# A change to a kernel

A Trainium2 kernel in raw Bass. Each change is traced through the code before it is run; then its result is given, and at the end why.

## The inputs

From the reference program:

~~~python
D_MODEL = 1024
BATCH = 1
SEQ = 128
DEPTH = 2
DEC_BATCH = 1
DEC_SEQ = 512
PAST_LEN = 128
GRID_W = 64
N_HEADS = 8
HEAD_DIM = 64
W_ATT = N_HEADS * HEAD_DIM
NA_ROWS = 8
NA_COLS = 16
NA_SPAN = 2 * NA_COLS
ROPE_BASE = 10000.0
Q_BLOCK = 128
W_CONV = 512
CONV_K = 31
W_POOL = 512
POOL_WINDOWS = (2, 4, 8, 16)
POOL_GROUP = W_POOL // len(POOL_WINDOWS)
W_SGU = 512
SGU_GROUPS = 4
SGU_GROUP_W = W_SGU // SGU_GROUPS
SGU_CHUNK = 128
N_BRANCH = 4
BRANCH_W = 512
N_EXPERTS = 16
EC_CAPACITY = 2
D_EXPERT = 1024
EPS = 1e-6
NEG_INF = -1e30
IN_SIZES = (W_ATT, W_ATT, W_ATT, 2 * W_CONV, W_POOL, W_SGU, W_SGU, N_BRANCH * D_MODEL)
D_IN = sum(IN_SIZES)
IN_SPLITS = tuple(int(s) for s in np.cumsum(IN_SIZES)[:-1])
kernel_name = "hybrid_diffusion_parallel_mixer_step"
_drawn_inputs = setup_inputs
def setup_inputs(seed: int = 0) -> dict:
    key = jax.random.key(seed)
    ks = iter(jax.random.split(key, 40))
    nrm = lambda shape, s: jax.random.normal(next(ks), shape, jnp.float32) * s
    D = D_MODEL
    return {
        'x_prompt': nrm((BATCH, SEQ, D), 1.0),
        'x_sample': nrm((DEC_BATCH, DEC_SEQ, D), 1.0),
        'cache_k': nrm((DEC_BATCH, DEPTH, N_HEADS, PAST_LEN, HEAD_DIM), 1.0),
        'cache_v': nrm((DEC_BATCH, DEPTH, N_HEADS, PAST_LEN, HEAD_DIM), 1.0),
        'c': nrm((DEC_BATCH, D), 1.0),
        'c_ctx': nrm((D,), 1.0),
        'w_ada': nrm((DEPTH, D, 6 * D), 0.5 * D ** -0.5),
        'b_ada': nrm((DEPTH, 6 * D), 0.02),
        'norm1_g': 1.0 + nrm((DEPTH, D), 0.02),
        'w_in': nrm((DEPTH, D, D_IN), D ** -0.5),
        'rpb': nrm((DEPTH, N_HEADS, 2 * NA_ROWS - 1, 2 * NA_COLS - 1), 0.1),
        'conv_w': nrm((DEPTH, CONV_K, W_CONV), CONV_K ** -0.5),
        'conv_b': nrm((DEPTH, W_CONV), 0.02),
        'conv_ln_g': 1.0 + nrm((DEPTH, W_CONV), 0.02),
        'conv_ln_b': nrm((DEPTH, W_CONV), 0.02),
        'pool_w': nrm((DEPTH, len(POOL_WINDOWS), POOL_GROUP, POOL_GROUP), POOL_GROUP ** -0.5),
        'pool_scale': 1.0 + nrm((DEPTH, W_POOL), 0.02),
        'sgu_ln_g': 1.0 + nrm((DEPTH, W_SGU), 0.02),
        'sgu_ln_b': nrm((DEPTH, W_SGU), 0.02),
        'sgu_w': nrm((DEPTH, SGU_GROUPS, SGU_CHUNK, SGU_CHUNK), SGU_CHUNK ** -0.5),
        'sgu_b': 1.0 + nrm((DEPTH, SGU_GROUPS, SGU_CHUNK), 0.02),
        'w_branch': nrm((DEPTH, N_BRANCH, BRANCH_W, D), BRANCH_W ** -0.5),
        'w_out': nrm((DEPTH, D, D), D ** -0.5),
        'norm2_g': 1.0 + nrm((DEPTH, D), 0.02),
        'w_router': nrm((DEPTH, D, N_EXPERTS), D ** -0.5),
        'w1': nrm((DEPTH, N_EXPERTS, D, D_EXPERT), D ** -0.5),
        'w3': nrm((DEPTH, N_EXPERTS, D, D_EXPERT), D ** -0.5),
        'w2': nrm((DEPTH, N_EXPERTS, D_EXPERT, D), D_EXPERT ** -0.5),
        'final_g': 1.0 + nrm((D,), 0.02),
    }
def setup_inputs(seed=0):
    import zlib
    import numpy as np
    out = dict(_drawn_inputs(seed))
    spreads = {}
    factors = {'cache_k': 3.915,
     'cache_v': 3.288,
     'norm1_g': 2.902,
     'rpb': 8.0,
     'conv_b': 7.116,
     'conv_ln_g': 8.0,
     'conv_ln_b': 21.395,
     'pool_scale': 8.0,
     'sgu_ln_g': 8.0,
     'sgu_ln_b': 8.0,
     'sgu_b': 8.0,
     'norm2_g': 6.863,
     'final_g': 7.448}
    for name, (base, spread) in spreads.items():
        noise = np.random.default_rng([zlib.crc32(name.encode()), seed]).standard_normal(out[name].shape)
        drawn = base * np.exp(spread * noise) if base else spread * noise
        out[name] = __import__('jax').numpy.asarray(drawn.astype(out[name].dtype))
    for name, factor in factors.items():
        out[name] = (out[name] * factor).astype(out[name].dtype)
    return out
~~~

## The kernel

This version passes the check below. Parts that the changes do not touch are left out, as marked.

~~~python
from contextlib import ExitStack
import numpy as np
import concourse.bass as bass
from concourse import mybir
F32 = mybir.dt.float32
U32 = mybir.dt.uint32
ALU = mybir.AluOpType
ACT = mybir.ActivationFunctionType
AX = mybir.AxisListType.X
P = 128
LAYERS = 2
D = 1024
KC = D // P
LAT, CTX = 512, 128
TOK = LAT + CTX
HALF = TOK // 2
TT = TOK // P
HEADS, HD = 8, 64
# ... lines 19 to 21 left out
BC = BW // P
# ... lines 23 to 29 left out
NE = 16
CAPL, CAPC = 2 * LAT // NE, 2 * CTX // NE
CAP = CAPL + CAPC
HALVES = 2 * NE
EPS = 1e-6
NEG = -1e30
SLOTS = 3
WIDE = 48
# ... lines 38 to 41 left out
PHASES = ("conv0", "conv1", "pool", "u", "v", "q", "k", "val")
# ... lines 43 to 47 left out
for _l in range(LAYERS):
    TILES.append([])
    for _name in PHASES:
        _n = ada_phase(_l, _name)
        TILES[_l] += [(_name, 0)] + ([("ada", _n)] if _n is not None else []) \
            + [(_name, _m) for _m in range(1, 5 if _name == "v" else 4)]
TILE_AT = [{_t: _n for _n, _t in enumerate(_tiles)} for _tiles in TILES]
MIX_ORDER = []
for _l in range(LAYERS):
    _order = [("ada", _n) for _n in range(ADA_EARLY[0])] if _l == 0 else []
    for _name in PHASES:
        _n = ada_phase(_l, _name)
        _order += [(_name, 0)] + ([("ada", _n)] if _n is not None else [])
    for _n in GATE_ORDER:
        _order += [("gate", 2 * _n), ("branch", _n), ("gate", 2 * _n + 1)]
    MIX_ORDER.append(_order + [("out", 0), ("out", 1)])
# ... lines 64 to 70 stand in the diff
    MIX_AT.append(_at)
    _at += len(MIX_ORDER[_l]) + (len(NEXT_ADA) if _l == 0 else 0)
    EXP_AT.append(_at)
    _at += EXP_BLOCKS * NE
BLOCK_AT = [{_b: MIX_AT[_l] + _n for _n, _b in enumerate(MIX_ORDER[_l])} for _l in range(LAYERS)]
for _n, _b in enumerate(NEXT_ADA):
    BLOCK_AT[1][_b] = EXP_AT[0] - len(NEXT_ADA) + _n
def tile_count(phase, m):
    return sum(name != "ada" for name, _ in TILES[0][:TILE_AT[0][phase, m] + 1])
def staged_before(l, n):
    return l * -(-(EXP_BLOCKS * NE - SLOTS - (n - SLOTS) % STAGES) // STAGES) + (n - SLOTS) // STAGES
# ... lines 82 to 86 left out
SQ_AT, ADD_AT, NORM_AT = {}, {}, {}
# ... lines 88 to 92 left out
    if _key[0] != "conv":
        NORM_AT[_key] = _norm
        _norm += 1
PER_LAYER = dict(
    x_stored=16, x_back=16, params_in=16, cache_in=32, ffn_zeroed=32, pads_zero=1,
    tile_done=33, conv_sig=8, conv_in=8, pool_in=8, u_ready=4, zv_ready=5, q_in=8, k_in=8, v_in=8,
    conv_summed=1, conv_mean=1, conv_centred=8, conv_var=1, conv_norm=6, conv_ready=4,
    pool_d=4, poolw_done=4, pool_ready=8, sgu_norm=5, sgu_mixed=4, sgu_ready=4, turned=8, roped=8,
    v_turned=5, v_tok=5, prob_pad=1, bias_built=24,
    s_done=20, s_ready=40, p_exp=40, p_norm=40, p_turned=40, pt_ready=40, o_done=20, o_ready=8,
# ... lines 103 to 109 stand in the diff
    for name, n in parts:
        out[name] = at
        at += n
    return out, at
PAR, NPAR = _layout([("b_ada", 48), ("g1", KC), ("g2", KC), ("conv_b", BC), ("conv_g", BC),
                     ("conv_beta", BC), ("pool_scale", BC), ("conv_w", BC * TAPS), ("router", KC * NE),
                     ("pool_w", BW), ("sgu_w", BW), ("sgu_g", BW), ("sgu_beta", BW), ("sgu_b", BW)])
CON, NCON = _layout([("cos", LAT), ("sin", LAT), ("ident", P), ("ones", P), ("perm", P),
                     ("mask", 3 * 32), ("edge", 4 * 2 * 8), ("final_g", KC)])
def group_major(ap):
# ... lines 120 to 122 left out
def step_kernel(nc, a):
    with ExitStack() as ctx:
        def sb(name, n):
            return ctx.enter_context(nc.sbuf_tensor(name, [P, n], F32))
        def sem(name):
            return ctx.enter_context(nc.semaphore(name))
# ... lines 129 to 132 left out
        region_b = sb("region_b", 3 * BC * TOK + BC * 656)
        region_r = sb("region_r", 7168)
# ... lines 135 to 138 left out
        rstd = sb("rstd", 656)
# ... lines 140 to 143 left out
        PS = [ctx.enter_context(nc.psum_tensor(f"ps{i}", [P, 2, 512], F32)) for i in range(4)]
# ... lines 145 to 156 left out
        br_att = region_b[:, 0:2560].rearrange("p (c t) -> p c t", c=BC)
        br_pool = region_b[:, 2560:5120].rearrange("p (c t) -> p c t", c=BC)
        br_sgu = region_b[:, 5120:7680].rearrange("p (c t) -> p c t", c=BC)
        br_conv = region_b[:, 7680:7680 + BC * 656].rearrange("p (c t) -> p c t", c=BC)
        YP = CPAD + LAT + CPAD + CTX + CPAD
        ypad = region_b[:, 0:BC * YP].rearrange("p (b t) -> p b t", b=BC)
        vT = br_att
        ada_row = region_x[:, 0:1024].rearrange("p (b n) -> p b n", b=2)
        ada_row_next = region_r[:, 6016:7040].rearrange("p (b n) -> p b n", b=2)
        mod_next = sig[:, 0:96].rearrange("p (c g) -> p c g", g=2)
        ada_part = small[:, 80:112].rearrange("p (m g c) -> p m g c", m=4, g=4)
        zp = region_r[:, 0:4 * PLEN].rearrange("p (c t) -> p c t", c=BC)
        zp_flat = region_r[:, 0:4 * PLEN]
        psum_a = region_r[:, 4 * PLEN:5 * PLEN]
        psum_b = region_r[:, 5 * PLEN:6 * PLEN]
# ... lines 172 to 174 left out
        k_rot = region_r[:, 0:2048].rearrange("p (c t) -> p c t", c=PAIRS)
        val = region_r[:, 2048:4608].rearrange("p (t c) -> p t c", t=TT)
        ck = region_r[:, 4608:5120].rearrange("p (c t) -> p c t", c=PAIRS)
        cv = region_r[:, 5120:5632]
        bias_m = region_r[:, 5632:7168].rearrange("p (b v s) -> p b v s", b=2, v=3)
        bias_w = rstd[:, 0:ROWS * WIDE].rearrange("p (r s) -> p r s", r=ROWS)
        prob = sq[:, 0:2 * 448].rearrange("p (b s) -> p b s", b=2)
        prob_t = [[sig[:, TOK + c * P:TOK + (c + 1) * P] for c in range(4)],
                  [sq[:, 896 + c * P:896 + (c + 1) * P] for c in range(3)] + [sig[:, TOK + 512:TOK + 640]]]
        gate = sig[:, 0:TOK]
        gv = region_x[:, 2560:5120].rearrange("p (t c) -> p t c", t=TT)
        mixed = region_x[:, 1920:2560]
        nmax, rsum, rinv = small[:, 0:2], small[:, 2:4], small[:, 4:6]
        stats6 = small[:, 8:38].rearrange("p (t s) -> p t s", t=TT)
        stats2 = small[:, 38:48].rearrange("p (t s) -> p t s", t=TT)
        vroot = small[:, 48:53]
        merged = region_x[:, :].rearrange("p (k t) -> p k t", k=KC)
# ... lines 192 to 197 stand in the diff
        xs = region_r[:, 0:KC * CAP].rearrange("p (k c) -> p k c", k=KC)
        HC = 4 * CAP
        sil = [region_r[:, 3200 + b * HC:3200 + (b + 1) * HC] for b in range(2)]
        xs_next = region_r[:, 3840:3840 + KC * CAP]
        act = region_r[:, 4608:4608 + KC * CAP].rearrange("p (f c) -> p f c", f=KC)
        yT = region_r[:, 5632:5632 + HC].rearrange("p (k c) -> p k c", k=4)
        logit_row = region_r[:, 2560:3200].rearrange("p (b t) -> p b t", b=2)
        affW = region_r[0:NE, 640:1280]
        best = region_r[0:NE, 1280:1280 + CAP]
        best_at = region_r[0:NE, 1408:1408 + CAP]
        aff = rstd[:, 0:80].rearrange("p (t e) -> p t e", t=TT)
# ... lines 209 to 221 stand in the diff
            tile_done conv_sig conv_in pool_in u_ready zv_ready q_in k_in v_in
            pads_zero conv_summed conv_mean conv_centred conv_var conv_norm conv_ready
            pool_d poolw_done pool_ready sgu_norm sgu_mixed sgu_ready turned roped
            v_turned v_tok prob_pad bias_built
            s_done s_ready p_exp p_norm p_turned pt_ready o_done o_ready
# ... lines 227 to 233 stand in the diff
        def linker(eng, own):
            n = {}
            def inc(ins, name=own, by=1):
                n[name] = n.get(name, 0) + by
                ins.then_inc(S[name], by)
                return n[name]
            def link(ins, name=own):
                eng.wait_ge(S[name], inc(ins, name))
            return link, inc
        def needs(eng, l):
            def need(name, n):
                eng.wait_ge(S[name], l * PER_LAYER[name] + n)
            return need
        @block.sync
        def _(sp):
# ... lines 249 to 255 left out
            for l in range(LAYERS):
                if l:
                    for half in range(2):
                        sp.wait_ge(S[f"ffn_in{half}"], 16 * l)
# ... lines 260 to 265 left out
                def load_stage(n):
# ... lines 267 to 269 left out
                    at = (n - SLOTS) % STAGES
                    sp.dma_start(stage[at], expert_block(n)).then_inc(stage_in[at], 16)
# ... lines 272 to 276 left out
                if l == 0:
                    for n, b in enumerate(NEXT_ADA):
# ... lines 279 to 284 left out
                for n in range(SLOTS + 3, EXP_BLOCKS * NE):
# ... lines 286 to 292 left out
        def _(pe):
# ... lines 294 to 305 left out
            def columns(split):
                return ((0, 0, HALF), (1, HALF, TOK)) if split == "half" else ((0, 0, LAT), (1, LAT, TOK))
# ... lines 308 to 311 left out
            def norm_sum(key):
                pe.wait_ge(S["square_used"], ADD_AT[key] + KC - 1)
                over_partitions(PS[2], rstd, columns("half"), S["norm_sum"])
# ... lines 315 to 317 left out
            def layer(l):
# ... lines 319 to 321 left out
                def evacuated(name, m):
# ... lines 323 to 325 left out
                    signal, each = {"pool": ("pool_in", 2), "u": ("u_ready", 1), "v": ("zv_ready", 1), "q": ("q_in", 2),
                                    "k": ("k_in", 2), "val": ("v_in", 2)}[name]
                    return signal, each * (m + 1)
# ... lines 329 to 338 left out
                def project(w, m, split):
                    ps = tile_slot()
                    for k in range(KC):
                        if tile[0] == 1:
                            h_chunk("in", l, k)
                        for b, t0, t1 in columns(split):
                            args = dict(start=k == 0, stop=k == KC - 1)
                            at = (ps[:, b, 0:t1 - t0], w[:, k, m * P:(m + 1) * P], h[:, k, t0:t1])
                            last = (pe.matmul if (k, b) == (KC - 1, 1) else mm)(*at, **args)
# ... lines 348 to 364 left out
                def ada_beside(phase, m):
                    n = ada_phase(l, phase)
                    if n is not None and m == 0:
                        ada_rows(l, n, tile_slot())
                    if n is not None and m == 1:
# ... lines 370 to 382 left out
                for phase, split in (("conv0", "group"), ("conv1", "group"), ("pool", "group"), ("u", "half")):
# ... lines 384 to 388 left out
                def conv_sum(done):
                    over_partitions(PS[3], rstd, ((0, 0, LAT), (1, CCTX, CLEN)), S[done])
# ... lines 391 to 457 left out
                def scores(u):
# ... lines 459 to 467 left out
                    if cb is None:
# ... lines 469 to 481 left out
                def turn_probs(u, hb):
# ... lines 483 to 485 left out
                    for i, (c0, _, _) in enumerate(key_chunks(units[u][1])):
                        last = pe.transpose(PS[2][:, 1, i * P:(i + 1) * P], prob[:, hb, c0:c0 + P], ident)
                    last.then_inc(S["p_turned"], 1)
                def weigh_values(u):
# ... lines 490 to 493 left out
                    if cb is None and m + 1 < PAIRS:
                        need("s_ready", 2 * u + 3)
                    chunks = key_chunks(cb)
                    for i, (_, n, src) in enumerate(chunks):
                        for hb in range(2):
                            rows, cols = slice(hb * HD, (hb + 1) * HD), slice((2 * m + hb) * HD, (2 * m + hb + 1) * HD)
                            out = PS[2][rows, 0, 384:512] if cb is None else PS[3][rows, 0, cb * P:(cb + 1) * P]
# ... lines 501 to 520 left out
                for o, n in enumerate(GATE_ORDER):
                    base = block_at["gate", 2 * n]
                    split = "group" if n == 1 else "half"
# ... lines 524 to 589 left out
                for k in range(KC):
                    h_chunk("mix", l, k)
                    at = PAR["router"] + k * NE
                    grp = slice(32 * (k % 4), 32 * (k % 4) + 32)
                    for b, t0, t1 in columns("half"):
                        last = (mm if (k, b) < (KC - 1, 1) else pe.matmul)(
                            PS[3][grp, b, 0:HALF], params[:, at:at + 32], h[:, k, t0:t1], start=k < 4, stop=k >= 4,
# ... lines 597 to 613 left out
                for t in range(TT):
                    last = pe.transpose(PS[2][0:NE, t // 4, (t % 4) * P:(t % 4 + 1) * P], aff[:, t, :], ident)
# ... lines 616 to 620 left out
                next_ada(("turn", 3))
                turn_h2(4)
                next_ada(("rows", 4), ("turn", 4), ("rows", 5), ("turn", 5))
                need("best_found", 1)
                pe.transpose(PS[3][0:CAP, 0, 0:NE], best, ident[0:NE, 0:NE])
                pe.transpose(PS[3][0:CAP, 0, NE:2 * NE], best_at, ident[0:NE, 0:NE]).then_inc(S["best_turned"], 1)
                a_ps, b_ps = PS[0][:, 0, 0:HC], PS[0][:, 1, 0:HC]
                y_ps, yt_ps = PS[1][:, 0, 0:HC], PS[3][:, 0, :]
                def turn(*args):
                    ins = pe.transpose(*args)
# ... lines 631 to 638 stand in the diff
                    last.then_inc(S["rows_turned"], 1)
                def turn_y(j):
                    need("y_copied", j + 2)
                    need("y_scaled", j + 2)
                    for k in range(4):
                        last = (pe.transpose if k == 3 else turn)(
                            yt_ps[0:CAP, k * P:(k + 1) * P], yT[:, k, :], ident)
                    last.then_inc(S["y_turned"], 1)
                def expert_block(n, turns, ps, moving, done):
                    w = weights(EXP_AT[l] + n, turns)
                    for m in range(4):
                        for k in range(KC):
                            for at in range(0, P, WCOLS):
                                z = (m, k, at) == (3, KC - 1, P - WCOLS)
                                ins = (pe.matmul if z else mm)(
                                    ps[at:at + WCOLS, m * CAP:(m + 1) * CAP],
                                    w[:, k, m * P + at:m * P + at + WCOLS], moving[:, k, :],
                                    start=k == 0, stop=k == KC - 1, tile_position=(0, at))
                    ins.then_inc(S[done], 1)
                    read(EXP_AT[l] + n)
                def expert_half(i, n, turns, second):
                    need("xs_ready", i + 1 if type(i) is not int or i else 2)
                    if type(i) is not int or i:
                        need("sil_ready", i)
# ... lines 663 to 669 stand in the diff
                    if second:
# ... lines 671 to 678 stand in the diff
                    expert_half(i, FIRST_BLOCKS, i - 2, True)
                for b in range(LAST_BLOCKS):
                    turn_y(HALVES - 3 + b)
                    need("act_ready", HALVES)
                    expert_block(FIRST_BLOCKS + LOOP_BLOCKS + b, 0, y_ps, act, "y_done")
                turn_y(HALVES - 1)
                need("xs_parked", HALVES)
                for k in range(KC):
                    if k % 4 == 0:
                        need(f"ffn_in{k // 4}", 16)
                    if k >= 2:
                        need("ffn_added", 2 * (k - 1))
                    for t in range(TT):
                        last = pe.transpose(PS[k % 2][:, t // 4, (t % 4) * P:(t % 4 + 1) * P],
                                            ffn_tok[:, t, k * P:(k + 1) * P], ident)
# ... lines 694 to 700 left out
        def _(sc):
# ... lines 702 to 706 left out
            def square(key, k, src, n):
                if k >= 3:
                    sc.wait_ge(S["square_used"], ADD_AT[key] + k - 2)
                dst = sq2[:, k % 2, 0:n] if k else rstd[:, 0:n]
# ... lines 711 to 714 left out
            def modulate(l, norm):
                at = KC * NORM_AT["mix" if norm else "in", l]
                sc.wait_ge(S["mod_ready"], 2 * l + norm + 1)
                for k in range(KC):
                    sc.wait_ge(S["xr_ready"], at + k + 1)
# ... lines 720 to 730 left out
            def layer(l):
# ... lines 732 to 735 left out
                def ada_between(phase, m):
                    n = ada_phase(l, phase)
                    if n is not None and m < 2:
# ... lines 739 to 743 left out
                if l == 0:
# ... lines 745 to 750 left out
                    root(1, rstd[:, 0:TOK])
# ... lines 752 to 760 left out
                for half in range(2):
                    sc.dma_start(a["ffn"][:, :, half * 512:(half + 1) * 512], zp_flat[:, 0:2560].rearrange("p (t d) -> p t d", t=TT))\
# ... lines 763 to 799 left out
                sc.activation(rstd[:, 0:CLEN], rstd[:, 0:CLEN], ACT.Sqrt).then_inc(S["root_ready"], 1)
# ... lines 801 to 828 left out
                def exp_scores(u, hb):
                    need("s_ready", 2 * u + hb + 1)
                    lo = 320 if units[u][1] is None else 64
# ... lines 832 to 880 left out
                root(3 * l + 3, rstd[:, 0:TOK])
# ... lines 882 to 894 left out
                sc.activation(affT[:, 0:LAT], PS[2][0:NE, 0, :], ACT.Copy).then_inc(S["aff_copied"], 1)
                sc.activation(affT[:, LAT:TOK], PS[2][0:NE, 1, 0:CTX], ACT.Copy).then_inc(S["aff_copied"], 1)
                def h_rows_out(t):
                    need("h2_turned", t + 1)
                    sc.activation(h_tok[:, t, :].rearrange("p (b d) -> p b d", b=2), PS[0][:, :, :],
                                  ACT.Copy).then_inc(S["h2_tok"], 1)
                    need("h2_tok", t + 1)
                    sc.dma_start(a["h_tok"][t * P:(t + 1) * P, :], h_tok[:, t, :]).then_inc(S["h2_stored"], 16)
# ... lines 903 to 907 left out
                    ada_rows_in(l + 1, 3, PS[1], ada_row_next)
                h_rows_out(2)
                h_rows_out(3)
                if l + 1 < LAYERS:
                    ada_parts_in(l + 1, 3, PS[1])
                h_rows_out(4)
                if l + 1 < LAYERS:
                    for n in range(4, ADA_EARLY[1]):
                        ada_rows_in(l + 1, n, PS[1], ada_row_next)
                        ada_parts_in(l + 1, n, PS[1])
                def scale_y(j):
# ... lines 919 to 925 stand in the diff
                sc.sem_inc(S["y_scaled"], 2)
                for i in range(HALVES):
                    need("a_done", i + 1)
                    if i >= 2:
                        need("act_ready", i // 2 * 2)
                    sc.activation(sil[i % 2], PS[0][:, 0, 0:HC], ACT.Silu).then_inc(S["sil_ready"], 1)
                    if i >= 3:
                        scale_y(i - 3)
                    n = (blocks_of(i)[2] or 0) + SLOTS
                    if SLOTS < n < EXP_BLOCKS * NE:
                        at, slot = (n - SLOTS) % STAGES, (EXP_AT[l] + n) % SLOTS
                        sc.wait_ge(stage_in[at], 16 * (staged_before(l, n) + 1))
                        sc.wait_ge(slot_used[slot], first_in_slot(EXP_AT[l] + n) + 1)
                        sc.activation(ring[:, slot * 4096:(slot + 1) * 4096], stage[at], ACT.Copy)\
                            .then_inc(slot_loaded[slot], 16)
# ... lines 941 to 948 stand in the diff
                    need("ffn_added", 2 * (k + 1))
                    square(("in", l + 1), k, x[:, k, :], TOK)
                root(3 * l + 4, rstd[:, 0:TOK])
            for l in range(LAYERS):
                layer(l)
        @block.vector
        def _(v):
            link, inc = linker(v, "dve_step")
            def add_square(key, k, n):
                v.wait_ge(S["squared"], SQ_AT[key] + k + 1)
                link(v.tensor_tensor(rstd[:, 0:n], rstd[:, 0:n], sq2[:, k % 2, 0:n], ALU.add), "square_used")
            def inverse_root(key, roots):
                v.wait_ge(S["norm_sum"], NORM_AT[key] + 1)
                inc(v.tensor_scalar(rstd[:, 0:TOK].rearrange("p (b t) -> p b t", b=2), PS[2][:, :, 0:HALF],
                                    1.0 / D, EPS, ALU.mult, ALU.add), "var_ready")
                v.wait_ge(S["root_ready"], roots)
                link(v.reciprocal(rstd[:, 0:TOK], rstd[:, 0:TOK]))
            def normalise(key, roots):
                inverse_root(key, roots)
                for k in range(KC):
                    v.tensor_tensor(h[:, k, :], x[:, k, :], rstd[:, 0:TOK], ALU.mult).then_inc(S["xr_ready"], 1)
            def modulation(l, norm, g, raw):
                n0, n1 = (0, 4 * ADA_EARLY[l]) if norm == 0 else (4 * ADA_EARLY[l], 48)
                v.wait_ge(S["mod_sum"], ADA_BLOCKS * l + n1 // 4)
                link(v.tensor_tensor(mod3[:, n0:n1, :], raw[:, n0:n1, :],
                                     par("b_ada", 48)[:, n0:n1].unsqueeze(2).broadcast_to([P, n1 - n0, 2]), ALU.add))
                link(v.scalar_tensor_tensor(msc[:, norm], mod3[:, 24 * norm + 8:24 * norm + 16, :], 1.0,
                                            par(g, KC).unsqueeze(2).broadcast_to([P, KC, 2]), ALU.add, ALU.mult),
                     "mod_ready")
            def layer(l):
# ... lines 979 to 997 left out
                for c in range(BC):
                    cw = par("conv_w", BC * TAPS)[:, c * TAPS:(c + 1) * TAPS]
                    yp, acc = ypad[:, c, :], br_conv[:, c, 0:CLEN]
                    link(v.tensor_scalar(acc, yp[:, 0:CLEN], cw[:, 0:1], par("conv_b", BC)[:, c:c + 1], ALU.mult, ALU.add))
                    for tap in range(1, TAPS):
                        if c < BC - 1 and tap == (TAPS - 1, TAPS // 2, TAPS // 3)[c]:
                            conv_input(c + 1)
                        link(v.scalar_tensor_tensor(acc, yp[:, tap:tap + CLEN], cw[:, tap:tap + 1], acc, ALU.mult, ALU.add))
                link(v.tensor_tensor(rstd[:, 0:CLEN], br_conv[:, 0, 0:CLEN], br_conv[:, 1, 0:CLEN], ALU.add))
                link(v.tensor_tensor(rstd[:, 0:CLEN], rstd[:, 0:CLEN], br_conv[:, 2, 0:CLEN], ALU.add))
                link(v.tensor_tensor(rstd[:, 0:CLEN], rstd[:, 0:CLEN], br_conv[:, 3, 0:CLEN], ALU.add), "conv_summed")
                need("conv_mean", 1)
                for c in range(BC):
                    for b, t0, t1 in ((0, 0, LAT), (1, CCTX, CLEN)):
                        v.scalar_tensor_tensor(br_conv[:, c, t0:t1], PS[3][:, b, 0:t1 - t0], -1.0 / BW,
                                               br_conv[:, c, t0:t1], ALU.mult, ALU.add).then_inc(S["conv_centred"], 1)
# ... lines 1014 to 1016 left out
                link(v.memset(rstd[:, LAT:CCTX], 1.0))
                for b, t0, t1 in ((0, 0, LAT), (1, CCTX, CLEN)):
                    link(v.tensor_scalar(rstd[:, t0:t1], PS[3][:, b, 0:t1 - t0], 1.0 / BW, EPS, ALU.mult, ALU.add),
                         "conv_norm")
                v.wait_ge(S["root_ready"], 4 * l + 2)
                link(v.reciprocal(rstd[:, 0:CLEN], rstd[:, 0:CLEN]))
                need("conv_centred", 2 * BC)
                for c in range(BC):
                    inc(v.tensor_tensor(br_conv[:, c, 0:CLEN], br_conv[:, c, 0:CLEN], rstd[:, 0:CLEN], ALU.mult),
# ... lines 1026 to 1030 left out
                link(v.tensor_scalar(vroot, stats2[:, :, 1], EPS, None, ALU.add), "var_ready")
                v.wait_ge(S["root_ready"], 4 * l + 3)
                link(v.reciprocal(vroot, vroot))
                for t in range(TT):
# ... lines 1035 to 1037 left out
                    link(v.tensor_tensor(gv[:, t, :], gv[:, t, :], par("sgu_beta", BW), ALU.add), "sgu_norm")
                def rope(n, src, dst, m, name):
# ... lines 1040 to 1043 left out
                    link(v.tensor_tensor(dst[:, m, :], dst[:, m, :], sig[:, 0:LAT], ALU.add), "roped")
# ... lines 1045 to 1052 left out
                def gate_tokens(g):
# ... lines 1054 to 1056 left out
                    link(v.tensor_tensor(mixed[:, 0:LAT].rearrange("p (t q) -> p t q", t=4),
                                         PS[3][:, 0, :].rearrange("p (t q) -> p t q", t=4),
                                         sb_row.unsqueeze(1).broadcast_to([P, 4, P]), ALU.add))
                    link(v.tensor_tensor(mixed[:, LAT:TOK], PS[3][:, 1, 0:CTX], sb_row, ALU.add))
# ... lines 1061 to 1063 left out
                def biased(u, hb):
# ... lines 1065 to 1069 left out
                    if cb is not None:
                        need("bias_built", 3 * (2 * m + hb + 1))
                        var = bias_m[:, hb, (0, 1, 1, 2)[cb], :]
                        link(v.tensor_tensor(pr[:, 64:320], ps[:, 0:256], var, ALU.add))
                    link(v.tensor_copy(pr[:, 320:448], ps[:, 256:384]))
                    lo = 320 if cb is None else 64
                    v.tensor_reduce(nmax[:, hb:hb + 1], pr[:, lo:448], AX, ALU.max, negate=True)\
                        .then_inc(S["s_ready"], 1)
                def normed(u, hb):
                    lo = 320 if units[u][1] is None else 64
# ... lines 1080 to 1105 left out
                for o, n in enumerate(GATE_ORDER):
                    for m in range(KC):
# ... lines 1108 to 1120 left out
                        if o:
                            link(v.tensor_tensor(merged[:, m, :], merged[:, m, :], gate, ALU.add), "br_used")
# ... lines 1123 to 1125 left out
                def add_gated(m, ps, gate):
                    for g, (b, t0, t1) in enumerate(((0, 0, LAT), (1, LAT, TOK))):
                        yield v.scalar_tensor_tensor(x[:, m, t0:t1], ps[:, b, 0:t1 - t0], mod3[:, gate + m, g:g + 1],
                                                     x[:, m, t0:t1], ALU.mult, ALU.add)
# ... lines 1130 to 1140 left out
                by_grp = PS[2][:, :, :].rearrange("p b n -> p (b n)")[:, 0:TOK]\
                    .rearrange("p (t g s) -> p t s g", t=TT, g=4)[:, :, 0:NE, :]
                link(v.tensor_reduce(aff, by_grp, AX, ALU.add))
                link(v.tensor_reduce(rt_max, aff, AX, ALU.max))
                link(v.tensor_tensor(aff, aff, rt_max.unsqueeze(2).broadcast_to([P, TT, NE]), ALU.subtract), "logit_sub")
                need("aff_exp", 1)
                link(v.tensor_reduce(rt_sum, aff, AX, ALU.add))
                link(v.reciprocal(rt_sum, rt_sum))
                link(v.tensor_tensor(aff, aff, rt_sum.unsqueeze(2).broadcast_to([P, TT, NE]), ALU.mult), "aff_ready")
                need("aff_copied", 2)
                link(v.tensor_copy(affW, affT))
                for c0, t0, t1, cap in ((0, 0, LAT, CAPL), (CAPL, LAT, TOK, CAPC)):
                    for c in range(c0, c0 + cap, 8):
                        link(v.max(best[:, c:c + 8], affW[:, t0:t1]))
                        link(v.max_index(best_raw[:, c:c + 8], best[:, c:c + 8], affW[:, t0:t1]))
                        if c + 8 < c0 + cap:
                            link(v.match_replace(affW[:, t0:t1], best[:, c:c + 8], affW[:, t0:t1], -1.0))
                link(v.tensor_copy(best_at[:, 0:CAPL], best_raw[:, 0:CAPL]))
                link(v.tensor_scalar(best_at[:, CAPL:CAP], best_raw[:, CAPL:CAP], float(LAT), None, ALU.add), "best_found")
                need("best_turned", 1)
# ... lines 1161 to 1166 stand in the diff
                    need("y_done", j + 1)
                    need("y_turned", j + 1)
                    v.tensor_copy(flat(yT), PS[1][:, 0, 0:HC]).then_inc(S["y_copied"], 1)
                def to_ring(m):
                    n = m + SLOTS
                    if n >= EXP_BLOCKS * NE:
                        return
                    at, slot = (n - SLOTS) % STAGES, (EXP_AT[l] + n) % SLOTS
                    v.wait_ge(stage_in[at], 16 * (staged_before(l, n) + 1))
                    v.wait_ge(slot_used[slot], first_in_slot(EXP_AT[l] + n) + 1)
                    v.tensor_copy(ring[:, slot * 4096:(slot + 1) * 4096], stage[at]).then_inc(slot_loaded[slot], 16)
                v.sem_inc(S["y_copied"], 1)
                for g in range(2):
                    need("rows_turned", g + 1)
                    v.tensor_copy(flat(xs)[:, g * HC:(g + 1) * HC], PS[2][:, g, 0:HC]).then_inc(S["xs_ready"], 1)
                for i in range(HALVES):
                    e, half = divmod(i, 2)
                    need("rows_turned", i + 3)
                    v.tensor_copy(xs_next[:, half * HC:(half + 1) * HC], PS[2][:, 0, 0:HC]).then_inc(S["xs_parked"], 1)
                    w1, w3, w2 = blocks_of(i)
                    to_ring(w1)
                    need("b_done", i + 1)
                    need("sil_ready", i + 1)
                    if half == 0:
                        inc(v.tensor_tensor(sil[0], PS[0][:, 1, 0:HC], sil[0], ALU.mult), "b_used")
                    elif e < NE - 1:
                        need("xs_parked", i + 1)
                        v.tensor_copy(flat(xs), xs_next).then_inc(S["xs_ready"], 2)
# ... lines 1195 to 1197 left out
                    if half:
                        link(v.tensor_tensor(flat(act)[:, HC:2 * HC], PS[0][:, 1, 0:HC], sil[1], ALU.mult), "b_used")
                        v.tensor_copy(flat(act)[:, 0:HC], sil[0]).then_inc(S["act_ready"], 2)
                for j in range(HALVES - 2, HALVES):
                    copy_y(j)
                for k in range(KC):
                    need("ffn_turned", k + 1)
                    for g, (b, t0, t1) in enumerate(((0, 0, LAT), (1, LAT, TOK))):
                        link(v.scalar_tensor_tensor(x[:, k, t0:t1], PS[k % 2][:, b, 0:t1 - t0], mod3[:, 40 + k, g:g + 1],
                                                    x[:, k, t0:t1], ALU.mult, ALU.add), "ffn_added")
# ... lines 1208 to 1219 left out
            for k in range(KC):
                v.scalar_tensor_tensor(h[:, k, :], x[:, k, :], con("final_g", KC)[:, k:k + 1], rstd[:, 0:TOK],
                                       ALU.mult, ALU.mult).then_inc(out_ready, 1)
        @block.gpsimd
        def _(g):
            g.wait_ge(start_in, 16 * 2)
            link, inc = linker(g, "pool_step")
            def ada_sum(l, n, raw):
                g.wait_ge(S["ada_part_in"], ADA_BLOCKS * l + n + 1)
                link(g.tensor_tensor(ada_part[:, :, 0:2, :], ada_part[:, :, 0:2, :], ada_part[:, :, 2:4, :], ALU.add),
                     "ada_half")
                g.tensor_tensor(raw[:, 4 * n:4 * n + 4, :], ada_part[:, :, 0, :], ada_part[:, :, 1, :],
                                ALU.add).then_inc(S["mod_sum"], 1)
            def modulate_context(l, norm):
                at = KC * NORM_AT["mix" if norm else "in", l]
                g.wait_ge(S["mod_ready"], 2 * l + norm + 1)
                for k in range(KC):
                    g.wait_ge(S["xr_ready"], at + k + 1)
                    g.tensor_scalar(h[:, k, LAT:TOK], h[:, k, LAT:TOK], msc[:, norm, k, 1:2],
                                    mod3[:, 24 * norm + k, 1:2], ALU.mult, ALU.add).then_inc(S["hc_ready"], 1)
            def layer(l):
# ... lines 1241 to 1248 stand in the diff
                first = ADA_EARLY[l] + 2
                early = sums.index(ADA_EARLY[l])
                for n in sums[:early]:
                    ada_sum(l, n, mod3)
                modulate_context(l, 0)
                for n in sums[early:sums.index(first)]:
                    ada_sum(l, n, mod3)
                for c in range(BC):
                    w = 2 << c
                    if c == 1:
# ... lines 1259 to 1262 left out
                    for d in range(c + 1):
                        dst = (psum_a, psum_b)[d % 2]
                        width -= 1 << d
                        link(g.tensor_tensor(dst[:, 0:width], src[:, 0:width], src[:, 1 << d:(1 << d) + width], ALU.add))
# ... lines 1267 to 1269 left out
                    for t0, n in ((0, LAT), (PCTX - PPAD, CTX)):
                        for e, at in enumerate((off + t0, off + t0 + n - 8)):
                            link(g.tensor_tensor(src[:, at:at + 8], src[:, at:at + 8], edge[:, e * 8:(e + 1) * 8], ALU.mult))
# ... lines 1273 to 1281 left out
                for head in range(HEADS):
# ... lines 1283 to 1288 left out
                    for var in range(3):
                        at = WIDE // 3 - 8 * var
                        g.tensor_tensor(
                            bias_m[:, head % 2, var, :].rearrange("p (g r j) -> p g r j", g=4, r=ROWS),
                            bias_w[:, :, at:at + 32].rearrange("p r (g j) -> p g r j", g=4),
                            mask[:, var, :].rearrange("p (g j) -> p g j", g=4).unsqueeze(2).broadcast_to([P, 4, ROWS, 8]),
                            ALU.add).then_inc(S["bias_built"], 1)
                if l + 1 < LAYERS:
                    ada_sum(l + 1, 0, mod_next)
                    ada_sum(l + 1, 1, mod_next)
                modulate_context(l, 1)
                if l + 1 < LAYERS:
                    for n in range(2, ADA_EARLY[l + 1]):
                        ada_sum(l + 1, n, mod_next)
# ... lines 1303 to 1327 stand in the diff
                    add_rows(j)
            for l in range(LAYERS):
                layer(l)
def span_start(cb):
    return min(max(cb * COLS - COLS // 2, 0), GRID_W - 2 * COLS)
def attention_units():
    return [(pair, cb) for pair in range(PAIRS) for cb in (0, 1, 2, 3, None)]
def key_chunks(cb):
    if cb is None:
        return [(320, P, 4)]
# ... lines 1338 to 1342 left out
def _constants():
    half, nf = HD // 2, HD // 4
# ... lines 1345 to 1349 left out
    for part, pos in ((0, tok // GRID_W), (1, tok % GRID_W)):
        ang = (pos[:, None].astype(np.float32) * inv[None, :]).astype(np.float32)
        for s in range(2):
            rows = slice(part * half + s * nf, part * half + (s + 1) * nf)
# ... lines 1354 to 1360 left out
    for var, cb in enumerate((0, 1, 3)):
# ... lines 1362 to 1385 left out
def kernel(**inputs):
# ... lines 1387 to 1392 left out
    conv = w_in[:, :, 1536:2560].reshape(L, D, 2, BC, P)[:, :, ::-1].transpose(0, 1, 3, 2, 4).reshape(L, D, 1024)
    parts = [conv, w_in[:, :, 2560:3072], w_in[:, :, 3072:3584], w_in[:, :, 3584:4096], w_in[:, :, 0:1536]]
    ada, into = _blocks(i["w_ada"]), _blocks(np.concatenate(parts, -1))
    at = {name: n for n, name in enumerate(PHASES)}
    gates = _blocks(w_in[:, :, 4096:])
    branches = [_blocks(i["w_branch"][:, n], D) for n in range(4)]
    outs = _blocks(i["w_out"])
    def weight_block(l, name, n):
        if name in at:
            return into[l, at[name]]
# ... lines 1403 to 1410 left out
    w_exp = w_exp.reshape(L, HALVES + 2, 3, P, 4096)
    w_first, w_last = w_exp[:, 0:2, 0:2].reshape(L, FIRST_BLOCKS, P, 4096), w_exp[:, HALVES:, 2]
    w_exp = w_exp[:, 2:HALVES]
    params = np.zeros((L, P, NPAR), np.float32)
    row = lambda v: np.broadcast_to(v.reshape(L, 1, -1), (L, P, v[0].size))
    for name, value in (
# ... lines 1417 to 1420 left out
            ("router", i["w_router"].reshape(L, KC, P, NE).transpose(0, 2, 1, 3).reshape(L, P, -1)),
# ... lines 1422 to 1437 left out
                                .reshape(P, -1), np.zeros((P, 30), np.float32)], 1),
        "consts": consts, "params": params, "bias": bias,
        "w_mix0": w_mix[0], "w_mix1": w_mix[1], "w_ada": w_ada, "w_exp": w_exp, "w_first": w_first, "w_last": w_last,
        "ck": i["cache_k"][0].reshape(L, PAIRS, 2, P, HD).transpose(0, 2, 4, 1, 3).reshape(L, P, PAIRS, P),
        "cv": i["cache_v"][0].transpose(0, 2, 1, 3).reshape(L, P, BW),
    }
    arrays = {k: np.ascontiguousarray(v) for k, v in arrays.items()}
    nc = bacc.Bacc("TRN2", target_bir_lowering=False, num_devices=1)
    a = {k: nc.dram_tensor(f"in_{k}", v.shape, F32, kind="ExternalInput").ap() for k, v in arrays.items()}
    a["x_store"] = nc.dram_tensor("x_store", (P, KC * TOK), F32, kind="Internal").ap()
# ... lines 1448 to 1453 stand in the diff
    step_kernel(nc, a)
    r = run(nc, [{f"in_{k}": v for k, v in arrays.items()}], core_ids=[0]).results[0]
    y = r["out_y"].transpose(1, 0, 2).reshape(D, TOK).T
    new_k = r["out_new_k"].reshape(L, 2, HD, PAIRS, CTX).transpose(0, 3, 1, 4, 2).reshape(1, L, HEADS, CTX, HD)
    new_v = r["out_new_v"].reshape(L, CTX, HEADS, HD).transpose(0, 2, 1, 3)[None]
    return (np.ascontiguousarray(y[LAT:][None]), np.ascontiguousarray(y[:LAT][None]),
            np.ascontiguousarray(new_k), np.ascontiguousarray(new_v))
~~~

## The check

Each version is built for the chip and then run in the instruction-level simulator with its race detector on. The run must end, and the outputs must be finite and agree with the reference within bounds. A version can fail by a data race, a semaphore race, a deadlock, NaN or inf, wrong values, a read of memory that it has not written, or a refusal by the build. The simulator fills memory that was never written with NaN and refuses most reads of bytes that still belong to an earlier tile.

## Change 1, to the kernel above

~~~diff
--- before.py
+++ after.py
@@ -64,7 +64,6 @@
 NEXT_ADA = [("ada", _n) for _n in range(ADA_EARLY[1])]
 EXP_BLOCKS = 6
 FIRST_BLOCKS, LOOP_BLOCKS, LAST_BLOCKS = 4, 3 * (HALVES - 2), 2
-FETCHES = HALVES + 2
 STAGES = 4
 MIX_AT, EXP_AT, _at = [], [], 0
 for _l in range(LAYERS):
@@ -103,7 +102,7 @@
     gate_done=32, gate_sig=64, br_done=32, br_used=32, out_done=8, x_mixed=16,
     logits=1, logit_rows=1, logit_turned=1, logit_sub=1, aff_exp=1, aff_ready=1, aff_turned=1, aff_copied=2,
     best_found=1, best_turned=1, slot_ready=1, h2_turned=5, h2_tok=5, h2_stored=80,
-    rows_turned=34, xs_parked=32, xs_ready=32, a_done=32, b_done=32, b_used=32, sil_ready=32, act_ready=32,
+    rows_turned=34, rows_split=32, xs_parked=32, xs_ready=32, a_done=32, b_done=32, b_used=32, sil_ready=32, act_ready=32,
     y_done=32, y_copied=33, y_turned=33, y_scaled=34, ffn_in0=16, ffn_in1=16, ffn_turned=8, ffn_added=16)
 def _layout(parts):
     at, out = 0, {}
@@ -192,6 +191,7 @@
         h_tok = region_x[:, :].rearrange("p (t d) -> p t d", t=TT)
         ffn_tok = h_tok
         xs_half = [region_b[0:CAP, b * 512:(b + 1) * 512] for b in range(2)]
+        xs_first, xs_rows = region_b[0:CAP, 0:D], region_r[0:CAP, 640:640 + D]
         y_tok = region_b[0:CAP, D:2 * D]
         affT = region_r[0:NE, 1664:2304]
         stage = [region_b[:, 2048:6144], region_b[:, 6144:10240], hT[:, 0:4096], region_x[:, 0:4096]]
@@ -209,13 +209,14 @@
         best_raw = region_r[0:NE, 1536:1536 + CAP].bitcast(U32)
         slot_gate = rstd[0:CAP, 80:80 + NE]
         slot_half = rstd[0:CAP, 112:112 + 2 * NE].bitcast(U32)
+        slot_row = rstd[0:CAP, 144:144 + NE].bitcast(U32)
         rt_max, rt_sum = small[:, 56:61], small[:, 61:66]
         slot_loaded = [sem(f"slot_loaded{i}") for i in range(SLOTS)]
         slot_used = [sem(f"slot_used{i}") for i in range(SLOTS)]
         stage_in = [sem(f"stage_in{i}") for i in range(STAGES)]
         start_in, cond_in, cond_ready = sem("start_in"), sem("cond_in"), sem("cond_ready")
         stored, kv_stored, bias_in = sem("stored"), sem("kv_stored"), sem("bias_in")
-        rows_in, rows_added = sem("rows_in"), [sem("rows_added0"), sem("rows_added1")]
+        rows_in, rows_added = [sem("rows_in0"), sem("rows_in1")], [sem("rows_added0"), sem("rows_added1")]
         out_ready = sem("out_ready")
         names = """x_stored x_back params_in cache_in ffn_zeroed dve_step pool_step
             squared square_used norm_sum var_ready root_ready xr_ready h_ready hc_ready ada_rows ada_row_in ada_turned ada_part_in ada_half mod_sum mod_ready
@@ -227,7 +228,7 @@
             gate_done gate_sig br_done br_used out_done x_mixed
             logits logit_rows logit_turned logit_sub aff_exp aff_ready aff_turned aff_copied
             best_found best_turned slot_ready h2_turned h2_tok h2_stored
-            rows_turned xs_parked xs_ready a_done b_done b_used sil_ready act_ready
+            rows_turned rows_split xs_parked xs_ready a_done b_done b_used sil_ready act_ready
             y_done y_copied y_turned y_scaled ffn_in0 ffn_in1 ffn_turned ffn_added""".split()
         S = {n: sem(n) for n in names}
         block = ctx.enter_context(nc.Block())
@@ -631,8 +632,11 @@
                     if pending:
                         ins.then_inc(slot_used[pending.pop(0)], 1)
                     return ins
-                def turn_rows(g, fetched, b=0):
-                    pe.wait_ge(rows_in, l * (16 * FETCHES) + fetched * 16)
+                def turn_rows(g, b=0):
+                    if type(g) is int and g < 2:
+                        pe.wait_ge(rows_in[0], l * (8 * NE) + 16)
+                    else:
+                        need("rows_split", g - 1)
                     for k in range(4):
                         last = (pe.transpose if k == 3 else turn)(
                             PS[2][:, b, k * CAP:(k + 1) * CAP], xs_half[b][:, k * P:(k + 1) * P], ident[0:CAP, 0:CAP])
@@ -663,7 +667,7 @@
                     expert_block(n, turns, a_ps, xs, "a_done")
                     if type(i) is not int or i:
                         need("xs_parked", i)
-                    turn_rows(i + 2, i + 3)
+                    turn_rows(i + 2)
                     if type(i) is not int or i:
                         need("b_used", i)
                     expert_block(n + 1, turns, b_ps, xs, "b_done")
@@ -671,8 +675,8 @@
                         turn_y(i - 3)
                         need("act_ready", i - 1)
                         expert_block(n + 2, turns, y_ps, act, "y_done")
-                turn_rows(0, 2, 0)
-                turn_rows(1, 2, 1)
+                turn_rows(0, 0)
+                turn_rows(1, 1)
                 expert_half(0, 0, 0, False)
                 expert_half(1, 2, 0, False)
                 with pe.Fori(2, HALVES) as i:
@@ -919,7 +923,7 @@
                     e, half = divmod(j, 2)
                     need("y_turned", j + 2)
                     if e:
-                        sc.wait_ge(rows_added[half], l * (16 * NE) + 16 * e)
+                        sc.wait_ge(rows_added[0], l * (16 * NE) + 16 * e)
                     sc.activation(y_tok[:, half * 512:(half + 1) * 512], PS[3][0:CAP, 0, :], ACT.Copy,
                                   scale=slot_gate[:, e:e + 1]).then_inc(S["y_scaled"], 1)
                 need("slot_ready", 1)
@@ -941,8 +945,8 @@
                 for j in range(HALVES - 3, HALVES):
                     scale_y(j)
                 need("h2_stored", 16 * TT)
-                for half in range(2):
-                    sc.wait_ge(rows_added[half], l * (16 * NE) + 16 * NE)
+                for half, each in enumerate((16 * NE, 16)):
+                    sc.wait_ge(rows_added[half], (l + 1) * each)
                     sc.dma_start(ffn_tok[:, :, half * 512:(half + 1) * 512], a["ffn"][:, :, half * 512:(half + 1) * 512])\
                         .then_inc(S[f"ffn_in{half}"], 16)
                 for k in range(KC):
@@ -1161,6 +1165,7 @@
                 for half in range(2):
                     link(v.tensor_scalar(slot_half.rearrange("p (e b) -> p e b", b=2)[:, :, half],
                                          PS[3][0:CAP, 0, NE:2 * NE], 2.0, float(half), ALU.mult, ALU.add))
+                link(v.tensor_copy(slot_row, PS[3][0:CAP, 0, NE:2 * NE]))
                 link(v.tensor_copy(slot_gate, PS[3][0:CAP, 0, 0:NE]), "slot_ready")
                 flat = lambda t: t.rearrange("p k c -> p (k c)")
                 def copy_y(j):
@@ -1241,8 +1246,8 @@
                 need = needs(g, l)
                 if l:
                     g.wait_ge(S["y_turned"], l * PER_LAYER["y_turned"])
-                    for half in range(2):
-                        g.wait_ge(rows_added[half], l * (16 * NE))
+                    for half, each in enumerate((16 * NE, 16)):
+                        g.wait_ge(rows_added[half], l * each)
                 link(g.memset(ypad, 0.0))
                 g.memset(zp, 0.0).then_inc(S["pads_zero"], 1)
                 sums = list(range(0 if l == 0 else ADA_EARLY[l], ADA_BLOCKS))
@@ -1303,25 +1308,40 @@
                 need("slot_ready", 1)
                 need("h2_stored", 16 * TT)
                 need("ffn_zeroed", 32)
-                def fetch_rows(n):
-                    if n >= 2:
-                        need("rows_turned", n if n > 2 else 1)
-                    at = n if n < HALVES else n - 2
-                    g.indirect_dma_start(out=xs_half[n if n < 2 else 0], out_offset=None, in_=a["h_rows"],
-                                         in_offset=bass.IndirectOffsetOnAxis(ap=slot_half[:, at:at + 1], axis=0))\
-                        .then_inc(rows_in, 16)
+                def fetch_rows(e):
+                    if e > 1:
+                        need("rows_split", 2 * e - 2)
+                    g.indirect_dma_start(out=xs_rows if e else xs_first, out_offset=None, in_=a["h_tok"],
+                                         in_offset=bass.IndirectOffsetOnAxis(ap=slot_row[:, e:e + 1], axis=0))\
+                        .then_inc(rows_in[e % 2], 16)
+                def split_rows(n):
+                    e = min(n, HALVES - 1) // 2
+                    g.wait_ge(rows_in[e % 2], l * (8 * NE) + 16 * (e // 2 + 1))
+                    need("rows_turned", n if n > 2 else 1)
+                    g.tensor_copy(xs_half[0], xs_rows[:, n % 2 * 512:(n % 2 + 1) * 512]).then_inc(S["rows_split"], 1)
                 def add_rows(j):
-                    half = j % 2
+                    e, half = divmod(j, 2)
+                    if e < NE - 1:
+                        if half:
+                            need("y_scaled", j + 3)
+                            g.indirect_dma_start(out=a["ffn_tok"], in_=y_tok, in_offset=None, compute_op=ALU.add,
+                                                 out_offset=bass.IndirectOffsetOnAxis(ap=slot_row[:, e:e + 1], axis=0))\
+                                .then_inc(rows_added[0], 16)
+                        return
                     need("y_scaled", j + 3)
                     g.indirect_dma_start(out=a["ffn_rows"], in_=y_tok[:, half * 512:(half + 1) * 512], in_offset=None,
                                          compute_op=ALU.add,
                                          out_offset=bass.IndirectOffsetOnAxis(ap=slot_half[:, j:j + 1], axis=0))\
                         .then_inc(rows_added[half], 16)
-                for n in range(3):
-                    fetch_rows(n)
+                fetch_rows(0)
+                fetch_rows(1)
+                split_rows(2)
                 for i in range(HALVES):
-                    if i + 3 < FETCHES:
-                        fetch_rows(i + 3)
+                    n = i + 3
+                    if n < HALVES + 2:
+                        split_rows(n)
+                        if n % 2 and n // 2 + 1 < NE:
+                            fetch_rows(n // 2 + 1)
                     if i >= 3:
                         add_rows(i - 3)
                 for j in range(HALVES - 3, HALVES):
@@ -1448,6 +1468,7 @@
     a["h_rows"] = nc.dram_tensor("h_rows", (2 * TOK, D // 2), F32, kind="Internal").ap()
     a["h_tok"] = a["h_rows"].rearrange("(t b) d -> t (b d)", b=2)
     a["ffn_rows"] = nc.dram_tensor("ffn_rows", (2 * TOK, D // 2), F32, kind="Internal").ap()
+    a["ffn_tok"] = a["ffn_rows"].rearrange("(t b) d -> t (b d)", b=2)
     a["ffn"] = a["ffn_rows"].rearrange("(t p b) d -> p t (b d)", p=P, b=2)
     for name, shape in (("y", (P, KC, TOK)), ("new_k", (L, P, PAIRS, CTX)), ("new_v", (L, CTX, BW))):
         a[name] = nc.dram_tensor(f"out_{name}", shape, F32, kind="ExternalOutput").ap()
~~~

### Trace

1. Hunks in order.
 - `FETCHES` removed.
 - `PER_LAYER` gains `rows_split=32`.
 - New `xs_first` = region_b[0:80, 0:1024] and `xs_rows` = region_r[0:80, 640:1664].
 - New `slot_row` = rstd[0:80, 144:160]; `rows_in` becomes two semaphores; the name `rows_split` is added.
 - PE `turn_rows` waits on `rows_in[0]` for g<2, else on `rows_split`; its callers lose an argument.
 - ScalarE `scale_y` waits only on `rows_added[0]`; the final waits become 256 and 16 per layer.
 - VectorE writes `slot_row`.
 - GpSimd's layer-start waits change to the same totals.
 - GpSimd fetches whole rows (1024 wide), splits them with `tensor_copy`, and scatters whole rows for experts 0 to 14, half rows for expert 15.
 - `a["ffn_tok"]` is a view [640, 1024] of `ffn_rows`.

2. Space. CAP = 64+16 = 80. region_r holds xs at 0:640, so xs_rows begins exactly after it. sil is 3200:3840, xs_next 3840:4480, act 4608:5248, yT 5632:5952, ada_row_next 6016:7040, affT 1664:2304. What overlaps xs_rows is affW (640:1280), best (1280:1360), best_at (1408:1488) and best_raw (1536:1616). Are those dead before expert 1's fetch lands? PE reads best and best_at for `best_turned`; VectorE waits for it, then links through to "slot_ready", and GpSimd does `need("slot_ready", 1)`. affW and best_raw were last touched by linked VectorE instructions before that. The zeroing DMA that reads zp_flat is covered by `need("ffn_zeroed", 32)`. All dead.

3. `slot_row`. rstd columns 144:160 follow slot_half (112:144) and are inside 656. It is written from PS[3][0:CAP, 0, 16:32], where best_at was transposed, converting fp32 to U32 as the slot_half write does. The index is the token itself, and h_tok is `"(t b) d -> t (b d)"`, so row t is h_rows rows 2t and 2t+1: the same data as before. The copy is linked before slot_ready. The next writer of rstd is ScalarE's square of ("in", l+1), after both final `rows_added` waits, so the scatters have finished reading offsets; the fetches finished long before, since each scatter's data descends from them.

4. `rows_in` counts. Each parity gets 8 fetches of 16, 128 per layer, matching `l * (8 * NE)`. `split_rows(2)`: e=1, waits rows_in[1] ≥ 16. n=4: e=2, rows_in[0] ≥ 32. n=31: e=15, rows_in[1] ≥ 128. n=32 and 33: e=min(n,31)//2=15, same 128, an already met wait. PE's g=0 and g=1 wait for rows_in[0] ≥ 16; can fetch 2 fill that count? Fetch 2 follows split_rows(3), which needs rows_turned 3, so both PE waits are past. Never are two fetches in flight on one semaphore, which is what the Trainium skill's DMA page asks where two DMAs share a count.

5. `rows_split` and xs_half[0]. Splits run n=2..33, giving 32 increments. PE g=2 waits for 1, g=33 for 32; with the Fori register i, g=i+2 is not int and takes the `need` branch. Overwrite question: split n replaces data read by transpose g=n-1; `need("rows_turned", n if n > 2 else 1)` gives rows_turned n, which counts g=0..n-1. For n=2, count 1 covers g=0, and g=1 reads xs_half[1], untouched. xs_first's landing precedes rows_turned 1 because PE waited on rows_in[0]. PSUM banks of the transposes are unchanged.

6. xs_rows reuse. Fetch e>1 needs rows_split 2e-2: splits 2..2e-1, both halves of expert e-1. First: after n=3, fetch 2 needs 2. Middle: n=15, fetch 8 needs 14. Last: n=29, fetch 15 needs 28. n=31 would be expert 16, excluded by `< NE`. The increment sits on the copy itself, so it is a completion. Splits 32 and 33 reread expert 15, still present and initialised. The copy is fp32 SBUF to SBUF on partitions 0 to 79, legal for GpSimd.

7. Scatter counts. Experts 0 to 14 add 15×16=240 on rows_added[0]; j=30 adds 16, total 256=16*NE. j=31 adds 16 on rows_added[1]. The final waits 256 and 16, times (l+1), and GpSimd's layer-start waits agree.

8. Ordering of accumulates. The skill's DMA page warns that an accumulate beside another access of the same bytes loses data. Scatter e needs y_scaled 2e+4, and scale_y(2e) waited rows_added[0] ≥ 16e, so all earlier scatters landed. Scatter e=14 (j=29) finishes before j=30 and j=31, which wait for 240 through scale_y. Those two go to rows 2t and 2t+1, disjoint. Tokens within one expert are distinct. Half 0's readback follows 256, and half 1's also follows it on ScalarE's queue, plus 16.

9. y_tok. The whole-row scatter reads both halves; y_scaled j+3 with j odd counts the 2 initial increments plus scale_y(0..j). Expert e+1's writes of either half wait for 16(e+1). Closed by `sc.wait_ge(rows_added[0], ...)`. For j=31, the wait of 240 was already met by j=30's wait, so the later increment does not change it.

10. Deadlock. scale_y(2) now needs scatter j=1 instead of j=0. ScalarE reaches it at i=5. GpSimd issues j=1 at i=4 after split_rows(7), which needs rows_turned 7, from PE half 4. PE half 4 up to turn_rows(6) asks sil_ready 4, xs_parked 4 and rows_split 5, all from trips at or before 3. j=1 also needs scale_y(1), ScalarE trip 4, fed by turn_y(1) in PE half 4, which asks y_scaled 3. None looks forward to ScalarE trip 5. Could the step be closed by PE at half 6? turn_y(3) asks y_scaled 5 = scale_y(2), after, not before. In general scale_y(2e) at trip 2e+3 depends on GpSimd trip 2e+2 and PE half 2e+2. Tail: scale_y(30) needs 240, from add_rows(29), first in GpSimd's tail, needing scale_y(29), which needs only 224. The exact place of VectorE's copy_y calls is left out; the change does not touch it.

11. Start of the phase. GpSimd issues fetches 0 and 1, then split_rows(2) blocks for rows_turned 1, which needs only fetch 0. At layer 1, rows_in[0] ≥ 144 and rows_split 32+1 follow the layer-0 totals. The zp memset over xs_rows waits for layer 0's y_turned total, after PE consumed every split.

12. Weighing. No printed access is unordered and every total balances. The riskiest new access is the fetch into xs_rows over the old routing buffers and unsplit rows; `need("slot_ready", 1)` and `need("rows_split", 2 * e - 2)` close it. What remains is how the indirect DMA takes the rearranged [640, 1024] views, on which the Trainium skill does not say, and the left-out lines. The forecast is a pass.

Verdict before the run: it passes the check (chance of passing: 84 in 100).

### Result

The version passed the check. It also gave the right result on a Trainium2 chip.

## Why change 1 passed

A near version failed with a semaphore race:

~~~text
SemaphoreRace: PE (I-3049) waits for semaphore $116 rows_in >= 16, which can be met by Pool (I-12618) (incremented it to 16) and also by Pool (I-12621) (incremented it to 32): on hardware the wait may pass after either.
~~~

From that version to this one:

~~~diff
--- before.py
+++ after.py
@@ -217,5 +217,5 @@
         start_in, cond_in, cond_ready = sem("start_in"), sem("cond_in"), sem("cond_ready")
         stored, kv_stored, bias_in = sem("stored"), sem("kv_stored"), sem("bias_in")
-        rows_in, rows_added = sem("rows_in"), [sem("rows_added0"), sem("rows_added1")]
+        rows_in, rows_added = [sem("rows_in0"), sem("rows_in1")], [sem("rows_added0"), sem("rows_added1")]
         out_ready = sem("out_ready")
         names = """x_stored x_back params_in cache_in ffn_zeroed dve_step pool_step
@@ -635,5 +635,5 @@
                 def turn_rows(g, b=0):
                     if type(g) is int and g < 2:
-                        pe.wait_ge(rows_in, l * (16 * NE) + 16)
+                        pe.wait_ge(rows_in[0], l * (8 * NE) + 16)
                     else:
                         need("rows_split", g - 1)
@@ -1314,7 +1314,8 @@
                     g.indirect_dma_start(out=xs_rows if e else xs_first, out_offset=None, in_=a["h_tok"],
                                          in_offset=bass.IndirectOffsetOnAxis(ap=slot_row[:, e:e + 1], axis=0))\
-                        .then_inc(rows_in, 16)
+                        .then_inc(rows_in[e % 2], 16)
                 def split_rows(n):
-                    g.wait_ge(rows_in, l * (16 * NE) + 16 * (min(n, HALVES - 1) // 2 + 1))
+                    e = min(n, HALVES - 1) // 2
+                    g.wait_ge(rows_in[e % 2], l * (8 * NE) + 16 * (e // 2 + 1))
                     need("rows_turned", n if n > 2 else 1)
                     g.tensor_copy(xs_half[0], xs_rows[:, n % 2 * 512:(n % 2 + 1) * 512]).then_inc(S["rows_split"], 1)
~~~

The place most easily broken is PE's wait for the first fetch. `fetch_rows(0)` and `fetch_rows(1)` are issued back to back: only `if e > 1:` adds a wait, so both DMAs are in flight together. They write different buffers, `xs_first` and `xs_rows`, and PE needs only the first before `turn_rows(0, 0)` and `turn_rows(1, 1)`.

In the near version both incremented one `rows_in`. The message reports exactly this: PE's wait for 16 can be met by Pool's increment to 16 or by the one to 32. I-12618 and I-12621 are likely the fetches for e=0 and e=1, and I-3049 one of the first two `turn_rows` waits in layer 0. `split_rows(2)` waited for 32 there, which did not protect PE's two waits for 16.

`.then_inc(rows_in[e % 2], 16)` with `pe.wait_ge(rows_in[0], l * (8 * NE) + 16)` removes fetch 1 from that count. The next increment of `rows_in[0]`, fetch 2, comes after `split_rows(3)`, which needs `rows_turned` 3, so both PE waits have passed. On `rows_in[1]`, fetch 3 comes after `split_rows(2)` has waited for fetch 1.

The rule is in the message. The Trainium skill's DMA page agrees: two DMAs in flight on one semaphore can fill its count before the earlier has landed. A chip run of the near version: not run.

The trace in hindsight. Step 4 decided it: it asked "can fetch 2 fill that count?" and closed it with `rows_turned` 3. Its counts hold: 8 fetches of 16 give 128 per parity and layer, with waits 16, 32 and 128.

Step 2 is false where it lists "What overlaps xs_rows is affW (640:1280), best (1280:1360), best_at (1408:1488) and best_raw (1536:1616)": `k_rot`, `region_r[:, 0:2048]`, also covers 640:1664, as does `zp_flat`, which the step names afterwards.

Step 12 ranked the `xs_rows` buffer as riskiest; the near run points to `rows_in`. Its doubt about the rearranged [640, 1024] views is settled by the simulator and chip results. Step 10 says that the place of VectorE's `copy_y` calls is left out; that holds only for the calls inside the loop, since the last two are printed under `for j in range(HALVES - 2, HALVES):`. No second fault was named.

To carry over. When fetches are issued ahead of their consumers, check for each wait whether another DMA already in flight increments the same semaphore. Splitting the count by parity, with a wait for each fetch's own count, holds only if each fetch is known to have landed, or the wait for it has passed, before the next of its parity is issued.
